# Two-layer decoder with pooling and convolution mixers, cross-attention and gated FFN

A Trainium2 kernel in Tile, and a series of changes to it. Each change is traced through the code, then its result is given.

The kernel streams 128 x 1024 weight units through the "w" tag of ten SBUF slots: `load_to` fetches a raw tile, and `split_to` makes of most units a high part on scalar and a low part on vector; the units named in `WHOLE` stay whole. `take` hands the next unit to a projection, whose three matmuls per chunk in `mm3` accumulate into PSUM banks of the "b" tag, which has seven. Two token halves and a key/value thread run as Python generators; while one issues matmuls, `background` advances norms, convolutions, attention and weight splits of all threads. The build runs under `tc.manual_schedule()`, and the class `Times` estimates when each engine is free so that the code itself chooses the order of issue.

## The inputs

The reference program's inputs, by name, type and shape:

~~~text
x_prompt: float32 [1, 1024, 1024]
x_sample: float32 [8, 8, 1024]
state_pool: float32 [1, 8, 15, 512]
state_conf: float32 [1, 8, 30, 512]
state_gconv: float32 [1, 8, 2, 1024]
state_ffn: float32 [2, 8, 2, 2816]
cache_mem_k: float32 [2, 8, 256, 4, 256]
cache_mem_v: float32 [2, 8, 256, 4, 256]
mem_prompt: float32 [1, 256, 1024]
norm_gains: float32 [2, 7, 1024]
w_in_even: float32 [1, 1024, 1536]
w_pool: float32 [1, 4, 128, 128]
pool_scale: float32 [1, 512]
conf_w: float32 [1, 31, 512]
conf_b: float32 [1, 512]
conf_ln_g: float32 [1, 512]
conf_ln_b: float32 [1, 512]
w_out_even: float32 [1, 1024, 1024]
w_in_odd: float32 [1, 1024, 3072]
gconv_w: float32 [1, 3, 1024]
w_out_odd: float32 [1, 1024, 1024]
w_mem_q: float32 [2, 1024, 1024]
w_mem_k: float32 [2, 1024, 1024]
w_mem_v: float32 [2, 1024, 1024]
w_mem_o: float32 [2, 1024, 1024]
w_ffn_gate: float32 [2, 1024, 2816]
w_ffn_up: float32 [2, 1024, 2816]
ffn_conv_w: float32 [2, 3, 2816]
ffn_conv_b: float32 [2, 2816]
w_ffn_down: float32 [2, 2816, 1024]
~~~

## The kernel

This version passes the check below. Parts that the changes do not touch are left out, as marked.

~~~python
import concourse.bass as bass
import concourse.tile as tile
from concourse import mybir
F32 = mybir.dt.float32
F32R = mybir.dt.float32r
I32 = mybir.dt.int32
AF = mybir.ActivationFunctionType
ALU = mybir.AluOpType
AX = mybir.AxisListType
P = 128
D = 1024
KC = 8
NP = 512
NS = 64
N2 = NP + NS
HB = N2 // 2
NF = 22
WINDOWS = (2, 4, 8, 16)
PB = 15
CW = 31
NH = 4
DH = 256
NM = 256
NB = 8
ZS = NS
RMS_EPS = 1e-6
LN_EPS = 1e-5
MIX_PRE, MIX_POST, X_PRE, X_POST, FFN_PRE, FFN_POST, MEM = range(7)
CONST_COLS = {}
# ... lines 30 to 39 left out
N_CONST = _lay_consts()
# ... lines 41 to 58 left out
class Times:
    FIXED = {"vector": 68, "scalar": 93, "gpsimd": 145}
    RATE = {"vector": 1.045, "scalar": 0.836, "gpsimd": 2.145}
    LATENCY = {"vector": 110, "scalar": 130, "gpsimd": 95, "tensor": 200, "dma": 0}
# ... lines 63 to 69 left out
    def ready(self, ap, engine=None, over=False):
        parts = self.written.get(ap.tensor.name)
        if not parts:
            return 0.0 if ap.space == bass.MemoryType.DRAM else float("inf")
        lo, hi = extent(ap)
        return max([t + (0 if e == engine and (over or e == "tensor") else self.LATENCY[e] + 20 * (engine == "tensor"))
                    for l, h, t, e in parts if l < hi and lo < h], default=0.0)
    def tile(self, ap, ring, n):
        r = self.rings.setdefault(ring, [])
        if len(r) == n:
            self.floor[ap.tensor.name] = self.last.get(r.pop(0), 0.0)
        r.append(ap.tensor.name)
        return ap
    def note(self, ap, t, engine):
# ... lines 84 to 88 left out
        self.last[name] = max(self.last.get(name, 0.0), t)
    def start(self, engine, outs, ins):
        t = self.free[engine]
        for a in ins:
# ... lines 93 to 98 left out
    def port(self, engine, t, ns):
# ... lines 100 to 103 left out
        return t
    def run(self, engine, ns, outs, ins, port=False):
        t = self.start(engine, outs, ins)
        if engine == "sync":
# ... lines 108 to 120 left out
    def __init__(self, tk, name):
        self.times, self.name = tk.times, name
        self.eng = getattr(tk.tc.nc, name)
# ... lines 124 to 171 left out
    def __init__(self, tk):
        for name in ("tensor", "vector", "scalar", "gpsimd", "sync"):
            setattr(self, name, Engine(tk, name))
class Slot:
    def __init__(self, tk, shape, dt, name):
        self.t = tk.S.tile(list(shape), dt, tag="s", name=name)
# ... lines 178 to 181 left out
    def __del__(self):
        self.live[self.name] -= 1
        self.freed.append(self.times.last.get(self.t.tensor.name, 0.0))
    def __getitem__(self, i):
        return self.t[i]
class Chunks:
    def __init__(self, tk, n, name):
        self.tk, self.n, self.name = tk, n, name
        self.slots = [None] * 4
    def __getitem__(self, c):
        if self.slots[c // 2] is None:
            self.slots[c // 2] = self.tk.s([P, 2, self.n], F32, self.name)
        return self.slots[c // 2][:, c % 2, :]
    def pair(self, i):
        self[2 * i]
        return self.slots[i].t
    def all(self):
        for i in range(4):
            self.pair(i)
        return self
    def clear(self):
        self.slots = [None] * 4
class Ops:
    def __init__(self, tk, n, name, made=KC):
        self.tk, self.n, self.name, self.made, self.started = tk, n, name, made, False
        self.slots = [None] * KC
    def __getitem__(self, c):
        if self.slots[c] is None:
            self.slots[c] = self.tk.s([P, 2, self.n], F32R, self.name)
        return self.slots[c].t
    def clear(self):
        self.slots = [None] * KC
# ... lines 214 to 222 left out
class Trunk:
# ... lines 224 to 235 left out
    def now(self):
        return self.times.free["tensor"]
    def idle(self, ns):
        self.times.free["tensor"] += ns
    def slack(self, engine, most=None):
        while self.times.free[engine] - self.now > (BACKLOG if most is None else most):
            yield "step"
    def after(self, *aps):
        while self.now < max(self.times.ready(a) for a in aps) + MARGIN:
            yield "step"
    def pipe(self, n, stages, cond=None, src=None):
        done = [0] * len(stages)
        times = [[0.0] * n for _ in stages]
        while done[-1] < n:
            some = False
            for i in reversed(range(len(stages))):
                c = done[i]
                if c >= n or (i and (done[i - 1] <= c or self.now < times[i - 1][c])):
                    continue
                if i + 1 < len(stages) and c - done[i + 1] >= 2:
                    continue
                engine, f = stages[i]
                if self.times.free[engine] - self.now > BACKLOG:
                    continue
                if i == 0 and (cond is not None and not cond() or src is not None and self.times.ready(src(c)) > self.now):
                    continue
                times[i][c] = self.times.free[f(c) or engine] + 100
# ... lines 263 to 265 left out
    def s(self, shape, dt, name):
        if self.count() >= NSLOT["s"]:
            raise RuntimeError("slots: %s for %s" % ({k: n for k, n in self.live.items() if n}, name))
        return Slot(self, shape, dt, name)
    def count(self):
        return sum(self.live.values())
    def room(self, n):
        return self.count() + n + max(2, sum(th.reserve + th.keep for th in self.threads)) <= NSLOT["s"]
    def tt(self, n=594, name="t"):
        return self.times.tile(self.T.tile([P, n], F32, tag="t", name=name), "t", NSLOT["t"])
    def bank(self, shape=(P, 512), name="b"):
        return self.times.tile(self.B.tile(list(shape), F32, tag="b", name=name, bufs=BANKS), "b", BANKS)
    def const(self, name, i, n=1):
        off = CONST_COLS[name][0]
        return self.cst[:, off + i:off + i + n]
    def gain(self, l, g, c):
        return self.const("gain", (l * 7 + g) * 8 + c)
    def load_to(self, i):
        while self.n_load < min(i, len(self.order)):
            w = self.times.tile(self.W.tile([P, 1024], F32, tag="w", name="wraw"), "w", NSLOT["w"])
            self.nc.sync.dma_start(w, self.t["w"][_INDEX[self.order[self.n_load]]])
            self.raw.append(w)
            self.n_load += 1
    def split_to(self, i):
        nc = self.nc
        while self.n_split < min(i, len(self.order)):
            self.load_to(self.n_split + 1)
            w = self.raw.pop(0)
            if self.order[self.n_split][0] in WHOLE:
                self.ready.append(w)
                self.n_split += 1
                continue
            hi = self.times.tile(self.W.tile([P, 1024], F32R, tag="w", name="whi"), "w", NSLOT["w"])
            nc.scalar.activation(out=hi, in_=w, func=AF.Copy)
            unit = self.order[self.n_split]
            self.n_split += 1
            if unit in self.kept:
                self.ready.append([hi, unit])
                continue
            lo = self.times.tile(self.W.tile([P, 1024], F32R, tag="w", name="wlo"), "w", NSLOT["w"])
            nc.vector.tensor_tensor(out=lo, in0=w, in1=hi.bitcast(F32), op=ALU.subtract)
            self.ready.append([hi, lo])
            if unit[0] in KEPT:
                self.kept[unit] = self.DR.tile([P, 1024], F32, name="lo_%s_%d" % unit)
                nc.gpsimd.dma_start(self.kept[unit], lo.bitcast(F32))
    def take(self, unit):
        nc = self.nc
        assert self.order[self.n_used] == unit
        self.n_used += 1
        self.split_to(self.n_used)
        while (self.n_split < self.n_used - 1 + MUST and self.raw
               and self.times.ready(self.raw[0]) <= self.now + SPLIT_BACKLOG):
            self.split_to(self.n_split + 1)
        self.load_to(self.n_used - 1 + AHEAD[0] + AHEAD[1])
        for w in self.ready[:LOW_AHEAD]:
            if isinstance(w, list) and isinstance(w[1], tuple):
                lo = self.times.tile(self.W.tile([P, 1024], F32R, tag="w", name="wlo"), "w", NSLOT["w"])
                nc.sync.dma_start(lo.bitcast(F32), self.kept[w[1]])
                w[1] = lo
        return self.ready.pop(0)
    def background(self):
        some = False
        for rank in range(3):
            if rank == 1:
                some = self.background_splits() or some
            for th, gen in [(x, g) for x in self.turn for g in x.bg if self.rank.get(g, 0) == rank]:
                while True:
                    try:
                        r = next(gen)
                    except StopIteration:
                        th.bg.remove(gen)
                        break
                    if r == "step":
                        break
                    some = True
        return some
    def background_splits(self):
        some = False
        free = self.times.free
        while (self.raw and self.n_split < self.n_used + AHEAD[0] and self.times.ready(self.raw[0]) <= self.now
               and max(free["vector"], free["scalar"]) - self.now <= SPLIT_BACKLOG):
            self.split_to(self.n_split + 1)
            some = True
        return some
# ... lines 350 to 360 left out
    def schedule(self, script):
        idle = 0
        for i, th in enumerate(script):
            self.turn = sorted(self.threads, key=lambda x: script.index(x, i) if x in script[i:] else len(script))
            phase = th.phase
            while th.phase == phase:
                if self.can_run(th):
                    th.want = next(th.gen)
                    if th.want == "phase":
                        th.want = None
# ... lines 371 to 373 left out
                    else:
                        continue
                    self.background()
                    idle = 0
                else:
                    idle = 0 if self.background() else idle + 1
                    self.idle(100)
                    if idle > 2000:
                        raise RuntimeError(
                            "stuck: %s, %s" % ([(x.name, x.phase, x.want, len(x.bg)) for x in self.threads],
                                               {k: n for k, n in self.live.items() if n}))
    def mm3(self, out, w, x, start, stop):
        nc = self.nc
        nc.tensor.matmul(out, lhsT=w[0], rhs=x[0], start=start, stop=False)
        nc.tensor.matmul(out, lhsT=w[0], rhs=x[1], start=False, stop=False)
        nc.tensor.matmul(out, lhsT=w[1], rhs=x[0], start=False, stop=stop)
    @staticmethod
    def wk(w, k):
        return w[0][:, k * P:(k + 1) * P], w[1][:, k * P:(k + 1) * P]
    def proj(self, w, xs, H):
        out = []
        for o, n in H.banks:
            b = self.bank()
            for k in range(KC):
                if xs.made <= k:
                    self.wait_made(xs, k)
                x = xs[k]
                self.mm3(b[:, :n], self.wk(w, k), (x[:, 0, o:o + n], x[:, 1, o:o + n]), k == 0, k == KC - 1)
                if k in MID:
                    self.background()
            out.append(b)
        return out
    def wait_made(self, xs, k):
        for _ in range(1000):
            self.background()
            if xs.made > k:
                return
            self.idle(100)
        raise RuntimeError("stuck at a chunk")
    def started(self, xs):
        if xs.made >= READY and self.count() + KC - xs.made <= NSLOT["s"]:
            xs.started = True
        return xs.started
    def split(self, dst, src):
        nc = self.nc
        nc.scalar.activation(out=dst[:, 0], in_=src, func=AF.Copy)
        nc.vector.tensor_tensor(out=dst[:, 1], in0=src, in1=dst[:, 0].bitcast(F32), op=ALU.subtract)
    def rstd_gen(self, acc, n, out, dim, eps):
        nc = self.nc
        offs = []
        o = 0
        while o < n:
            offs.append((o, min(P, n - o)))
            o += P
        nt = len(offs)
        yield from self.after(acc)
        ps = self.bank(name="psum_s")
        for j, (o, m) in enumerate(offs):
            o = o + m - P
            nc.tensor.matmul(ps[:, j:j + 1], lhsT=acc[:, o:o + P], rhs=self.ones[:, 0:1])
        r = self.rsqrt(ps[:, :nt], nt, dim, eps)
        yield from self.after(r)
        for o, m in self.spans(n):
            pb = self.bank(name="psum_r") if out is not None else self.norm_bank()
            for i in range(o // P, -(-(o + m) // P)):
                w = min(P, o + m - i * P)
# ... lines 440 to 445 left out
    def norm_bank(self):
        return self.times.tile(self.B.tile([P, 512], F32, tag="n", name="psum_n"), "n", 1)
    def rs(self, n):
        return self.tt(name="rs") if n > 512 else None
    @staticmethod
    def spans(n):
        return [(o, min(512, n - o)) for o in range(0, n, 512)]
    def rsqrt(self, ps, n, dim, eps):
        nc = self.nc
        v, g, r, q, y = (self.R.tile([P, 8], F32, tag=t, name=t)[:, :n] for t in ("v", "g", "r", "q", "y"))
# ... lines 456 to 474 left out
        def add():
            if c:
                nc.vector.tensor_tensor(out=acc, in0=acc, in1=sq, op=ALU.add)
# ... lines 478 to 485 left out
        def gained(c):
            hs[c] = self.tt(name="h")[:, :n]
            nc.vector.scalar_tensor_tensor(out=hs[c], in0=x[c], scalar=self.gain(l, g, c), in1=r,
                                           op0=ALU.mult, op1=ALU.mult)
            ops[c]
        def high(c):
            nc.scalar.activation(out=ops[c][:, 0], in_=hs[c], func=AF.Copy)
        def low(c):
            nc.vector.tensor_tensor(out=ops[c][:, 1], in0=hs.pop(c), in1=ops[c][:, 0].bitcast(F32), op=ALU.subtract)
            ops.made = c + 1
# ... lines 496 to 500 left out
        def square(c):
            sq[c] = acc if c == 0 else self.tt(name="sq")[:, :n]
            nc.scalar.activation(out=sq[c], in_=x[c], func=AF.Square)
        def add(c):
            s = sq.pop(c)
            if c:
                nc.vector.tensor_tensor(out=acc, in0=acc, in1=s, op=ALU.add)
        return [("scalar", square), ("vector", add)]
    def postnorm_gen(self, H, l, g, x, y, acc, y_out=None):
# ... lines 510 to 512 left out
        def gained(c):
            hs[c] = self.tt(name="h")[:, :n]
            nc.vector.scalar_tensor_tensor(out=hs[c], in0=y[c], scalar=self.gain(l, g, c), in1=r,
                                           op0=ALU.mult, op1=ALU.mult)
        def add(c):
            nc.vector.tensor_tensor(out=x[c], in0=x[c], in1=hs.pop(c), op=ALU.add)
            if y_out is not None and c % 2:
                nc.sync.dma_start(y_out[:, c - 1:c + 1, :], x.pair(c // 2))
        stages = [("vector", gained), ("vector", add)]
        acc2 = None
        if y_out is None:
            acc2 = self.tt(name="acc")[:, :n]
            stages += self.squares(acc2, x, n)
        yield from self.pipe(KC, stages)
        y.clear()
        return acc2
    def chain_gen(self, H, l, g, y, acc, l2, g2, ops, src, dst, y_out=None):
        x = Chunks(self, H.n, "x")
        while not self.room(4):
            yield "step"
        self.load_x(x, src)
# ... lines 534 to 539 left out
    def load_x(self, x, src):
        for i in range(4):
            self.nc.sync.dma_start(x.pair(i), src[:, 2 * i:2 * i + 2, :])
    def out_proj(self, th, H, name, ops, y, acc):
        nc = self.nc
        added = None
        for c in range(KC):
            w = self.take((name, c))
            banks = self.proj(w, ops, H)
            yc = y[c]
            for b, (o, n) in zip(banks, H.banks):
                nc.scalar.activation(out=yc[:, o:o + n], in_=b[:, :n], func=AF.Copy)
            added = self.square_add(acc[:, :H.n], yc, H.n, c, added)
            yield "pe"
        added()
        ops.clear()
    def even_in(self, th, H, ops, cat):
        nc = self.nc
        us = [None] * 4
        cbs = [self.s([P, 2, H.n], F32, "cb") for _ in range(2)]
        ready = [0] * 4
        L = CW - 1
        th.bg.append(self.conv_gen(H, us, cbs, ready))
        self.rank[th.bg[-1]] = CONV_RANK + H.i
        th.bg.append(self.ln_gen(H, cbs, ready, cat))
        for c in (0, 3, 2, 1):
            yield ("slots", 1)
            w = self.take(("in_even", 4 + c))
            b1 = self.proj(w, ops, H)
            yield "pe"
            w = self.take(("in_even", 8 + c))
            b2 = self.proj(w, ops, H)
            sg = self.tt(name="sg")
            for b, (o, n) in zip(b2, H.banks):
                nc.scalar.activation(out=sg[:, o:o + n], in_=b[:, :n], func=AF.Sigmoid)
            u = self.s([P, L + NP + NB * (L + 8) if H.i else L + NP], F32, "u")
            us_ = None
            if H.i == 0:
                nc.gpsimd.memset(u[:, 0:L], 0.0)
            else:
                nc.gpsimd.tensor_copy(out=u[:, 0:L], in_=self.carry_u[:, c, :])
                us_ = u[:, L + NP:].rearrange("p (b t) -> p b t", t=L + 8)
                nc.sync.dma_start(us_[:, :, 0:L], self.t["st_conf"][:, c])
            for bi, bo, n, to, kind in H.pieces:
                dst, like = u[:, L + to:L + to + n], lambda a: a
                if kind == "s":
                    dst, like = us_[:, :, L:], lambda a: a.rearrange("p (b t) -> p b t", t=8)
                nc.vector.tensor_tensor(out=dst, in0=like(b1[bi][:, bo:bo + n]), in1=like(sg[:, to:to + n]),
                                        op=ALU.mult)
            b1 = b2 = None
            if H.i == 0:
                nc.gpsimd.tensor_copy(out=self.carry_u[:, c, :], in_=u[:, NP:NP + L])
# ... lines 592 to 598 left out
        for g in range(4):
            yield ("slots", 1)
            w = self.take(("in_even", g))
            b1 = self.proj(w, ops, H)
            pls.append(self.s([P, 2, H.n], F32R, "pl"))
            self.pool_chunk(th, H, g, b1, pls)
            yield "pe"
        ops.clear()
# ... lines 607 to 611 left out
        for g in range(4):
            yield ("slots", 1)
            sc = self.const("pool_scale", g)
            x, c = pls[g], cat[g]
            for o, n in H.banks:
                b = self.bank()
                self.mm3(b[:, :n], (self.wpool[:, 0, g, :], self.wpool[:, 1, g, :]),
                         (x[:, 0, o:o + n], x[:, 1, o:o + n]), True, True)
                nc.scalar.activation(out=c[:, 0, o:o + n], in_=b[:, :n], func=AF.Copy, scale=sc)
# ... lines 621 to 626 left out
    def pool_chunk(self, th, H, g, banks, pls):
# ... lines 628 to 636 left out
        else:
            nc.gpsimd.tensor_copy(out=a[:, 0:PB], in_=self.carry_a[:, g, :])
            as3 = self.times.tile(self.T.tile([P, 3, NB, PB + 8], F32, tag="t", name="as"), "t", NSLOT["t"])
# ... lines 640 to 708 left out
    def ln_gen(self, H, cbs, ready, cat):
        nc, n = self.nc, H.n
        cb = [cbs[c // 2][:, c % 2, :] for c in range(4)]
        acc, seen = None, []
        while len(seen) < 4:
            c = [c for c in range(4) if ready[c] and c not in seen]
            if not c:
                yield "step"
                continue
            seen.append(c[0])
            if len(seen) > 1:
                last, acc = acc, acc or self.tt(name="acc")[:, :n]
                nc.vector.tensor_tensor(out=acc, in0=last or cb[seen[0]], in1=cb[c[0]], op=ALU.add)
        yield from self.after(acc)
        acc2 = self.tt(name="acc2")[:, :n]
        mus = []
        for o, m in H.banks:
            b = self.bank(name="mu")
            nc.tensor.matmul(b[:, :m], lhsT=self.ones, rhs=acc[:, o:o + m])
            mus.append(b)
        def centre(c):
            for b, (o, m) in zip(mus, H.banks):
                nc.vector.scalar_tensor_tensor(out=cb[c][:, o:o + m], in0=b[:, :m], scalar=-1.0 / 512,
                                               in1=cb[c][:, o:o + m], op0=ALU.mult, op1=ALU.add)
        yield from self.pipe(4, [("vector", centre)] + self.squares(acc2, cb, n))
        r = yield from self.rstd_gen(acc2, n, self.rs(n), 512, LN_EPS)
        def scale(c):
            nc.vector.tensor_tensor(out=cb[c], in0=cb[c], in1=r, op=ALU.mult)
        def silu(c):
            nc.scalar.activation(out=cb[c], in_=cb[c], func=AF.Silu, scale=self.const("ln_g", c),
                                 bias=self.const("ln_b", c))
            nc.scalar.activation(out=cat[4 + c][:, 0], in_=cb[c], func=AF.Copy)
        def low(c):
            nc.vector.tensor_tensor(out=cat[4 + c][:, 1], in0=cb[c], in1=cat[4 + c][:, 0].bitcast(F32),
                                    op=ALU.subtract)
        yield from self.pipe(4, [("vector", scale), ("scalar", silu), ("vector", low)], lambda: self.room(1))
        cbs.clear()
    def taps(self, ext, cv, n, ws, bias=None):
        nc = self.nc
        if bias is None:
            nc.scalar.activation(out=cv[:, :n], in_=ext[:, 0:n], func=AF.Copy, scale=ws[0])
        else:
            nc.scalar.activation(out=cv[:, :n], in_=ext[:, 0:n], func=AF.Identity, scale=ws[0], bias=bias)
        for j in (1, 2):
            nc.vector.scalar_tensor_tensor(out=cv[:, :n], in0=ext[:, j:j + n], scalar=ws[j], in1=cv[:, :n],
                                           op0=ALU.mult, op1=ALU.add)
    def ext_prefix(self, H, ext, carry, c, st):
        nc = self.nc
        if H.i == 0:
            nc.gpsimd.memset(ext[:, 0:2], 0.0)
        else:
            nc.gpsimd.tensor_copy(out=ext[:, 0:2], in_=carry[:, c, :])
            nc.gpsimd.tensor_copy(out=ext[:, 514:594].rearrange("p (b t) -> p b t", t=10)[:, :, 0:2],
                                  in_=st[:, c, :].rearrange("p (b t) -> p b t", t=2))
# ... lines 763 to 770 left out
    def ext_views(self, H, ext, sh):
        out = []
        for bi, bo, n, to, kind in H.pieces:
            if kind == "p":
                out.append((bi, slice(bo, bo + n), slice(to, to + n), ext[:, sh + to:sh + to + n], lambda a: a))
            else:
                v = ext[:, 514:594].rearrange("p (b t) -> p b t", t=10)[:, :, sh:sh + 8]
                out.append((bi, slice(bo, bo + n), slice(to, to + n), v,
                            lambda a: a.rearrange("p (b t) -> p b t", t=8)))
        return out
    def odd_in(self, th, H, ops, yv):
        nc = self.nc
        ne = NP if H.i == 0 else 592
        st = outc = None
        if H.i == 1:
            st = self.times.tile(self.T.tile([P, 8, 16], F32, tag="t", name="st_g"), "t", NSLOT["t"])
            nc.sync.dma_start(st, self.t["st_gconv"])
            outc = self.times.tile(self.T.tile([P, 8, 18], F32, tag="t", name="out_g"), "t", NSLOT["t"])
        for c in range(8):
            th.reserve = 9 - c
            w = self.take(("in_odd", c))
            bx = self.proj(w, ops, H)
            xs = self.tt(name="xin")
            for b, (o, n) in zip(bx, H.banks):
                nc.scalar.activation(out=xs[:, o:o + n], in_=b[:, :n], func=AF.Copy)
            yield "pe"
            w = self.take(("in_odd", 16 + c))
            bc = self.proj(w, ops, H)
            ext = self.tt(name="ext")
            self.ext_prefix(H, ext, self.carry_g, c, st)
            for bi, bs, ts, v, like in self.ext_views(H, ext, 2):
                nc.vector.tensor_tensor(out=v, in0=like(bc[bi][:, bs]), in1=like(xs[:, ts]), op=ALU.mult)
            self.ext_states(H, ext, self.carry_g, c, outc)
            cv = self.tt(name="cv")
            self.taps(ext, cv, ne, [self.const("gconv_w", c * 3 + j) for j in range(3)])
            yield "pe"
            yield ("slots", 1)
            w = self.take(("in_odd", 8 + c))
            bb = self.proj(w, ops, H)
            z = self.tt(name="z")[:, :H.n]
            for bi, bs, ts, v, like in self.ext_views(H, cv, 0):
                nc.vector.tensor_tensor(out=like(z[:, ts]), in0=like(bb[bi][:, bs]), in1=v, op=ALU.mult)
            self.split(yv[c], z)
            if c == 7:
                ops.clear()
                th.reserve = 0
# ... lines 817 to 819 left out
    def kv_thread(self, th):
        nc = self.nc
        mem = [self.s([P, 4, NM], F32, "mem") for _ in range(2)]
        for i in range(2):
            nc.sync.dma_start(mem[i].t, self.t["mem"][:, 4 * i:4 * i + 4, :])
            self.load_to(i + 1)
        todo, made, normed = [], [], []
        def chunk(c):
            return mem[c // 4][:, c % 4, :]
        def norm_gen():
            acc = self.tt(name="acc")[:, :NM]
            yield from self.pipe(KC, self.squares(acc, [chunk(c) for c in range(KC)], NM), src=chunk)
            rm = yield from self.rstd_gen(acc, NM, self.tt(name="rm"), D, RMS_EPS)
            def scaled(c):
                nc.vector.tensor_tensor(out=chunk(c), in0=chunk(c), in1=rm, op=ALU.mult)
                normed.append(c)
            yield from self.pipe(KC, [("vector", scaled)])
        def op_gen(l, ops):
            while len(normed) < KC:
                yield "step"
            def gained(c):
                nc.scalar.activation(out=ops[c], in_=chunk(c), func=AF.Copy, scale=self.gain(l, MEM, c))
                made.append(l)
            yield from self.pipe(KC, [("scalar", gained)], src=chunk)
        def out_gen():
            for l in range(2):
                for kind in "kv":
                    for c in range(KC):
                        while not todo:
                            yield "step"
                        yield from self.after(todo[0])
# ... lines 851 to 866 left out
        for l in range(2):
# ... lines 868 to 871 left out
            if l == 0:
                th.bg += [norm_gen(), out_gen()]
                yield "phase"
            yield ("wait", lambda: l in made)
            for kind in "kv":
                for c in range(KC):
                    yield ("wait", lambda: len(todo) < 4)
                    w = self.take(("%s%d" % (kind, l), c))
                    b = self.bank()
                    for k in range(KC):
                        yield ("wait", lambda: made.count(l) > k)
                        nc.tensor.matmul(b[:, :NM], lhsT=w[:, k * P:(k + 1) * P], rhs=mops[l][k], start=k == 0,
                                         stop=k == KC - 1)
# ... lines 885 to 914 left out
    def softmax(self, bank, pr, nt, m=P):
        nc = self.nc
        sc = DH ** -0.5
        mx = self.R.tile([P, 4], F32, tag="mx", name="mx")[:m]
        nc.vector.tensor_reduce(out=mx[:, :nt], in_=bank, axis=AX.X, op=ALU.max, negate=True)
        nc.vector.tensor_scalar(out=mx[:, :nt], in0=mx[:, :nt], scalar1=sc, scalar2=None, op0=ALU.mult)
        sm = self.R.tile([P, 4], F32, tag="sm", name="sm")[:m]
# ... lines 922 to 928 left out
    def free(self, n):
        while self.count() + n > NSLOT["s"]:
            yield "step"
# ... lines 932 to 959 left out
    def outputs_gen(self, l, pr, o):
        nc = self.nc
        for h in range(NH):
            while h not in pr:
                yield "step"
            yield from self.free(3)
# ... lines 966 to 970 left out
            for kc in range(2):
                yield from self.slack("vector")
                b = self.bank()
                for j in range(4):
                    nc.tensor.transpose(b[:, j * P:(j + 1) * P], p[:, j, kc * P:(kc + 1) * P], self.ident)
# ... lines 976 to 979 left out
            yield from self.after(pts[0].t, pts[1].t)
            for dc in range(2):
                yield from self.slack("scalar")
                b = self.bank()
                for kc in range(2):
                    self.mm3(b, (v[:, 0, kc, dc * P:(dc + 1) * P], v[:, 1, kc, dc * P:(dc + 1) * P]),
                             (pts[kc][:, 0, :], pts[kc][:, 1, :]), kc == 0, kc == 1)
                nc.scalar.activation(out=o[2 * h + dc][:, :NP], in_=b, func=AF.Copy)
                yield
            v = pts = None
    def attention_gen(self, th, l, H, q, done, out):
# ... lines 991 to 996 left out
        for gens in parts:
            while gens:
                some = False
                for g in list(gens):
                    try:
                        some = next(g) is None or some
                    except StopIteration:
                        gens.remove(g)
                        some = True
                if not some:
                    yield "step"
                else:
                    yield
        th.keep = 0
        def high(c):
            nc.scalar.activation(out=out[c][:, 0], in_=q[c], func=AF.Copy)
        def low(c):
            nc.vector.tensor_tensor(out=out[c][:, 1], in0=q[c], in1=out[c][:, 0].bitcast(F32), op=ALU.subtract)
        yield from self.pipe(KC, [("scalar", high), ("vector", low)], lambda: self.room(1), src=lambda c: q[c])
    def attend(self, th, H, l, ops, out):
        nc = self.nc
        q, done = Chunks(self, H.n, "q"), [0]
        th.keep = KEEP
        th.bg.append(self.attention_gen(th, l, H, q, done, out))
        self.rank[th.bg[-1]] = ATT_RANK
        for h in range(NH):
            yield ("slots", 1)
            for dc in range(2):
                w = self.take(("q%d" % l, 2 * h + dc))
                banks = self.proj(w, ops, H)
                for b, (o, n) in zip(banks, H.banks):
                    nc.scalar.activation(out=q[2 * h + dc][:, o:o + n], in_=b[:, :n], func=AF.Copy)
                if dc == 0:
                    yield "pe"
            done[0] = h + 1
            if h == NH - 1:
                ops.clear()
            yield "phase"
        yield "bg"
    def ffn(self, th, H, l, ops, ys, acc, last=None):
        nc = self.nc
        ne = NP if H.i == 0 else 592
        st = outc = None
        if H.i == 1:
            st = self.times.tile(self.T.tile([P, NF, 16], F32, tag="t", name="st_f"), "t", NSLOT["t"])
            nc.sync.dma_start(st, self.t["st_ffn"][l])
            outc = self.times.tile(self.T.tile([P, NF, 18], F32, tag="t", name="out_f"), "t", NSLOT["t"])
        zs = {}
        def down(f0):
            z = [zs.pop(f0), zs.pop(f0 + 1)]
            if f0 == NF - 2 and last is not None:
                ws = [self.take(("down%d" % l, f0 + i)) for i in range(2)]
                for o, n in H.banks:
                    added = None
                    for c in range(KC):
                        b = self.bank()
                        for i in range(2):
                            self.mm3(b[:, :n], self.wk(ws[c // 4], (c % 4) * 2 + i),
                                     (z[i][:, 0, o:o + n], z[i][:, 1, o:o + n]), i == 0, i == 1)
                        yc = ys[c][:, o:o + n]
# ... lines 1057 to 1063 left out
            added = None
            for c in range(KC):
                if c % 4 == 0:
                    w = self.take(("down%d" % l, f0 + c // 4))
                for o, n in H.banks:
                    b = self.bank()
                    for i in range(2):
                        self.mm3(b[:, :n], self.wk(w, (c % 4) * 2 + i), (z[i][:, 0, o:o + n], z[i][:, 1, o:o + n]),
                                 i == 0, i == 1)
                    if f0 == 0:
                        nc.scalar.activation(out=ys[c][:, o:o + n], in_=b[:, :n], func=AF.Copy)
                    else:
                        nc.vector.tensor_tensor(out=ys[c][:, o:o + n], in0=ys[c][:, o:o + n], in1=b[:, :n],
                                                op=ALU.add)
                if f0 == NF - 2:
                    added = self.square_add(acc[:, :H.n], ys[c], H.n, c, added)
                if c == 3:
                    yield "pe"
            if added:
                added()
            yield "pe"
        for f in range(NF):
            th.reserve = max(0, 4 - len(zs)) + (4 if f < 3 else 0)
            w = self.take(("gate%d" % l, f))
            bg_ = self.proj(w, ops, H)
            ext = self.tt(name="ext")
            self.ext_prefix(H, ext, self.carry_f, f, st)
            for bi, bs, ts, v, like in self.ext_views(H, ext, 2):
                nc.scalar.activation(out=v, in_=like(bg_[bi][:, bs]), func=AF.Copy)
            self.ext_states(H, ext, self.carry_f, f, outc)
            cv = self.tt(name="cv")
            self.taps(ext, cv, ne, [self.const("ffn_w", (l * NF + f) * 3 + j) for j in range(3)],
                      self.const("ffn_b", l * NF + f))
            nc.scalar.activation(out=cv[:, :ne], in_=cv[:, :ne], func=AF.Silu)
            yield "pe"
            yield ("slots", 1)
            w = self.take(("up%d" % l, f))
            bu = self.proj(w, ops, H)
            z = self.tt(name="z")[:, :H.n]
            for bi, bs, ts, v, like in self.ext_views(H, cv, 0):
                nc.vector.tensor_tensor(out=like(z[:, ts]), in0=like(bu[bi][:, bs]), in1=v, op=ALU.mult)
            zs[f] = self.s([P, 2, H.n], F32R, "z")
            self.split(zs[f], z)
            yield "phase"
            if f % 2 == 0 and f > 0:
                if f == 2:
                    yield ("slots", 4)
                    ys.all()
                yield from down(f - 2)
                yield "phase"
        ops.clear()
        th.reserve = 0
        yield from down(NF - 2)
        if H.i == 1:
            nc.gpsimd.dma_start(self.t["o_ffn"][l], outc)
    def half_thread(self, th, H):
        def chunks(name):
            return Chunks(self, H.n, name)
        def ops(name):
            return Ops(self, H.n, name)
# ... lines 1124 to 1169 left out
                def last(o, n):
                    return self.last_gen(H, y, acc, x, o, n, self.t["y%d" % H.i])
# ... lines 1172 to 1180 left out
        def gained(c):
            hs[c] = self.tt(name="h")[:, :n]
            nc.vector.scalar_tensor_tensor(out=hs[c], in0=y[c][:, o:o + n], scalar=self.gain(1, FFN_POST, c),
                                           in1=r, op0=ALU.mult, op1=ALU.mult)
        def add(c):
            xc = x[c][:, o:o + n]
            nc.vector.tensor_tensor(out=xc, in0=xc, in1=hs.pop(c), op=ALU.add)
            if c % 2:
                nc.sync.dma_start(y_out[:, c - 1:c + 1, o:o + n], x.pair(c // 2)[:, :, o:o + n])
        yield from self.pipe(KC, [("vector", gained), ("vector", add)])
    def run(self):
        nc, t = self.nc, self.t
        C = self.C
        self.cst = C.tile([P, N_CONST], F32, name="cst")
        nc.scalar.dma_start(self.cst, t["consts"])
        self.ident = self.const("ident", 0, P)
        self.ones = C.tile([P, P], F32, name="ones")
        nc.vector.memset(self.ones, 1.0)
        self.zero = C.tile([P, 1], F32, name="zero")
        nc.vector.memset(self.zero, 0.0)
        first = C.tile([P, 1], F32, name="first")
        nc.scalar.activation(out=first, in_=self.zero, func=AF.Square)
        self.carry_u = C.tile([P, 4, CW - 1], F32, name="carry_u")
        self.carry_a = C.tile([P, 4, PB], F32, name="carry_a")
        self.carry_g = C.tile([P, 8, 2], F32, name="carry_g")
        self.carry_f = C.tile([P, NF, 2], F32, name="carry_f")
        self.wp = C.tile([P, 4, P], F32, name="wp")
# ... lines 1208 to 1226 left out
SCRIPT = """
# ... lines 1228 to 1245 left out
def phases(thread):
    if thread == "k":
        return [[]] + [[("%s%d" % (n, l), c + i) for i in range(2)] for l in range(2) for n in "kv" for c in range(0, 8, 2)]
    return [[]] + layer_units(0) + layer_units(1)
class Samples:
    def __init__(self, tk, l, o):
        self.tk, self.l, self.o = tk, l, o
        self.raw, self.parts, self.pr = {}, {}, {}
        self.order = [(kind, h, i) for h in range(NH) for kind in "kv" for i in range(4)]
# ... lines 1255 to 1261 left out
    def diagonal(z, part):
        return z.t.rearrange("p (b n) -> p b n", n=2 * ZS + 8)[:, :, part * ZS:part * ZS + 8]
# ... lines 1264 to 1269 left out
    def load(self, job):
        kind, h, i = job
        t = self.tk.s([P, 1024], F32, "cache")
        self.tk.nc.sync.dma_start(t.t, self.tk.t["cache_" + kind][self.l, h, i])
        self.raw[job] = t
# ... lines 1275 to 1281 left out
    def loader(self):
        tk = self.tk
        jobs, raw = list(self.order), []
        while jobs or raw:
# ... lines 1286 to 1294 left out
            else:
                yield "step"
    def product(self, kind, h, zs, banks):
        tk = self.tk
        for i in range(4):
# ... lines 1300 to 1316 left out
    def rows(self, b, out):
        nc = self.tk.nc
        lo = self.tk.tt(name="slo")[:NS, :256]
        nc.scalar.activation(out=lo, in_=b[NS:, :256], func=AF.Copy)
        nc.vector.tensor_tensor(out=out, in0=b[:NS, :256], in1=lo, op=ALU.add)
# ... lines 1322 to 1365 left out
CUT_AHEAD = 1
AHEAD = (3, 2)
CACHE_AHEAD = 1
CACHE_ROOM = 4
KEEP = 3
SPLIT_BACKLOG = 1500
MUST = 3
MARGIN = 0
CONV_ORDER = (0, 3, 2, 1)
READY = 2
KEPT = ("in_even", "out_even", "q0", "o0")
LOW_AHEAD = 3
WHOLE = ("k0", "v0", "k1", "v1")
CONV_RANK, ATT_RANK = 1, 1
BACKLOG = 2000
CONV_BACKLOG = 2000
MID = (1, 3, 5)
BANKS = 7
# ... lines 1384 to 1390 left out
_INDEX = {u: i for i, u in enumerate(_units())}
N_UNITS = len(_INDEX)
IN_SHAPES = {
# ... lines 1394 to 1398 left out
OUT_SHAPES = {
# ... lines 1400 to 1403 left out
def build(tc, t):
    from contextlib import ExitStack
    with ExitStack() as ctx:
        C = ctx.enter_context(tc.tile_pool(name="c", bufs=1))
        R = ctx.enter_context(tc.tile_pool(name="r", bufs=2))
        S = ctx.enter_context(tc.tile_pool(name="s", bufs=NSLOT["s"]))
        T = ctx.enter_context(tc.tile_pool(name="t", bufs=NSLOT["t"]))
        W = ctx.enter_context(tc.tile_pool(name="w", bufs=NSLOT["w"]))
        B = ctx.enter_context(tc.tile_pool(name="b", bufs=1, space=bass.MemoryType.PSUM))
        DR = ctx.enter_context(tc.tile_pool(name="d", bufs=1, space=bass.MemoryType.DRAM))
        with tc.manual_schedule():
            k = Trunk(tc, t, (S, T, W, B, C, R))
            k.DR = DR
            k.kd = [DR.tile([P, KC, NM], F32, name="kd%d" % l) for l in range(2)]
            k.vd = [DR.tile([2, P, D], F32, name="vd%d" % l) for l in range(2)]
            k.xd = [DR.tile([P, KC, h.n], F32, name="xd%d" % h.i) for h in k.halves]
            k.run()
NSLOT = {"s": 30, "t": 11, "w": 10}
def lay_out(inp):
    import numpy as np
    i = {k: np.asarray(v) for k, v in inp.items()}
    def units(w):
        m = w.shape[1] // P
        return w.reshape(8, P, m, P).transpose(2, 1, 0, 3).reshape(m, P, 1024)
    def pairs(w):
        return w.reshape(NF // 2, 2, P, 2, 4, P).transpose(0, 3, 2, 4, 1, 5).reshape(NF, P, 1024)
# ... lines 1430 to 1440 left out
    def cm(a):
        n, d = a.shape
        return a.T.reshape(d // P, P, n).transpose(1, 0, 2)
# ... lines 1444 to 1449 left out
    def st(a):
        b, n, ch = a.shape
        return a.transpose(2, 0, 1).reshape(ch // P, P, b, n).transpose(1, 0, 2, 3)
# ... lines 1453 to 1460 left out
    def ch(a):
        c = a.shape[-1] // P
        return np.moveaxis(a.reshape(a.shape[:-1] + (c, P)), -1, 0)
# ... lines 1464 to 1480 left out
    def tm(a):
        return a.transpose(2, 1, 0).reshape(a.shape[2], -1)
# ... lines 1483 to 1485 left out
    def sp(a):
        return tm(a)[None]
    def ss(a):
        return a.transpose(2, 3, 1, 0).reshape(a.shape[2], a.shape[3], -1)
# ... lines 1490 to 1500 left out
def kernel(**inputs):
# ... lines 1502 to 1506 left out
    for n, s in IN_SHAPES.items():
        assert arrays[n].shape == tuple(s), (n, arrays[n].shape, s)
        t[n] = nc.dram_tensor(n, s, mybir.dt.from_np(arrays[n].dtype), kind="ExternalInput").ap()
    for n, s in OUT_SHAPES.items():
        t[n] = nc.dram_tensor(n, s, F32, kind="ExternalOutput").ap()
# ... lines 1512 to 1516 left out
~~~

## The check

Each version is built for the chip and then run in the instruction-level simulator with its race detector on. The run must end, and the outputs must be finite and agree with the reference within bounds. A version can fail by a data race (a PSUM bank conflict among them), a semaphore race, a deadlock, NaN or inf, wrong values, a read of memory that it has not written, or a refusal by the build. The simulator fills memory that was never written with NaN and refuses most reads of bytes that still belong to an earlier tile. Tile gives a tile its slot at its first write; tiles of one tag take their slots in the order in which the code first writes them, while other ready work may be reordered; a deadlock over slots is found when the kernel is built.

## Change 1, to the kernel above

~~~diff
--- before.py
+++ after.py
@@ -308,7 +308,7 @@
             if unit[0] in KEPT:
                 self.kept[unit] = self.DR.tile([P, 1024], F32, name="lo_%s_%d" % unit)
                 nc.gpsimd.dma_start(self.kept[unit], lo.bitcast(F32))
-    def take(self, unit):
+    def take(self, unit, held=0):
         nc = self.nc
         assert self.order[self.n_used] == unit
         self.n_used += 1
@@ -403,6 +403,22 @@
                     self.background()
             out.append(b)
         return out
+    def proj_two(self, units, xs, H):
+        if xs.made == KC:
+            for u in units:
+                yield self.proj(self.take(u), xs, H)
+            return
+        ws = [self.take(u) for u in units]
+        outs = [[self.bank() for _ in H.banks] for _ in units]
+        for k in range(KC):
+            if xs.made <= k:
+                self.wait_made(xs, k)
+            x = xs[k]
+            for w, banks in zip(ws, outs):
+                for b, (o, n) in zip(banks, H.banks):
+                    self.mm3(b[:, :n], self.wk(w, k), (x[:, 0, o:o + n], x[:, 1, o:o + n]), k == 0, k == KC - 1)
+                self.background()
+        yield from outs
     def wait_made(self, xs, k):
         for _ in range(1000):
             self.background()
@@ -564,11 +580,10 @@
         th.bg.append(self.ln_gen(H, cbs, ready, cat))
         for c in (0, 3, 2, 1):
             yield ("slots", 1)
-            w = self.take(("in_even", 4 + c))
-            b1 = self.proj(w, ops, H)
+            two = self.proj_two([("in_even", 4 + c), ("in_even", 8 + c)], ops, H)
+            b1 = next(two)
             yield "pe"
-            w = self.take(("in_even", 8 + c))
-            b2 = self.proj(w, ops, H)
+            b2 = next(two)
             sg = self.tt(name="sg")
             for b, (o, n) in zip(b2, H.banks):
                 nc.scalar.activation(out=sg[:, o:o + n], in_=b[:, :n], func=AF.Sigmoid)
@@ -788,14 +803,13 @@
             outc = self.times.tile(self.T.tile([P, 8, 18], F32, tag="t", name="out_g"), "t", NSLOT["t"])
         for c in range(8):
             th.reserve = 9 - c
-            w = self.take(("in_odd", c))
-            bx = self.proj(w, ops, H)
+            two = self.proj_two([("in_odd", c), ("in_odd", 16 + c)], ops, H)
+            bx = next(two)
             xs = self.tt(name="xin")
             for b, (o, n) in zip(bx, H.banks):
                 nc.scalar.activation(out=xs[:, o:o + n], in_=b[:, :n], func=AF.Copy)
             yield "pe"
-            w = self.take(("in_odd", 16 + c))
-            bc = self.proj(w, ops, H)
+            bc = next(two)
             ext = self.tt(name="ext")
             self.ext_prefix(H, ext, self.carry_g, c, st)
             for bi, bs, ts, v, like in self.ext_views(H, ext, 2):
@@ -1021,9 +1035,9 @@
         self.rank[th.bg[-1]] = ATT_RANK
         for h in range(NH):
             yield ("slots", 1)
+            two = self.proj_two([("q%d" % l, 2 * h + dc) for dc in range(2)], ops, H)
             for dc in range(2):
-                w = self.take(("q%d" % l, 2 * h + dc))
-                banks = self.proj(w, ops, H)
+                banks = next(two)
                 for b, (o, n) in zip(banks, H.banks):
                     nc.scalar.activation(out=q[2 * h + dc][:, o:o + n], in_=b[:, :n], func=AF.Copy)
                 if dc == 0:
@@ -1084,8 +1098,8 @@
             yield "pe"
         for f in range(NF):
             th.reserve = max(0, 4 - len(zs)) + (4 if f < 3 else 0)
-            w = self.take(("gate%d" % l, f))
-            bg_ = self.proj(w, ops, H)
+            two = self.proj_two([("gate%d" % l, f), ("up%d" % l, f)], ops, H)
+            bg_ = next(two)
             ext = self.tt(name="ext")
             self.ext_prefix(H, ext, self.carry_f, f, st)
             for bi, bs, ts, v, like in self.ext_views(H, ext, 2):
@@ -1097,8 +1111,7 @@
             nc.scalar.activation(out=cv[:, :ne], in_=cv[:, :ne], func=AF.Silu)
             yield "pe"
             yield ("slots", 1)
-            w = self.take(("up%d" % l, f))
-            bu = self.proj(w, ops, H)
+            bu = next(two)
             z = self.tt(name="z")[:, :H.n]
             for bi, bs, ts, v, like in self.ext_views(H, cv, 0):
                 nc.vector.tensor_tensor(out=like(z[:, ts]), in0=like(bu[bi][:, bs]), in1=v, op=ALU.mult)
~~~

The change adds `proj_two`, which takes two weight units together and interleaves their matmuls over `k` while `xs` is incomplete, and uses it in four projections. Two things are to be checked: whether every "w" tile written by `take` or `background_splits` gets a slot while both units in `ws` are held, and whether "b" tiles allocated by `self.background()` never need a bank still held in `outs`.

Call the two units A and B and the next ones C to F. After the second `take`, `n_used` counts B: its `while` can reach `n_used - 1 + MUST`, unit D, and `load_to` reaches `n_used + 4`, unit F. The pairs of A to D fill 8 slots and the raw tiles of E and F fill 2, which is all ten. `background_splits` in the loop still admits E by `self.n_split < self.n_used + AHEAD[0]`; its guards look at arrival and backlog, not slots. The `whi` of E is an eleventh tile.

The pairs of A and B come free after their `k == 7` matmuls, issued later in the loop. C, D and both raw tiles are read later or by this split. The path starts with `xs.made < KC`, and later chunks' `high(c)` queue behind the waiting activation on scalar, whose order of issue `tc.manual_schedule()` fixes as written. Split, chunks, matmuls and release wait in a circle.

The banks play no part: `outs` needs at most four of seven.

Verdict: it deadlocks.

Result: the version deadlocked.

~~~text
DeadlockException: Deadlock detected!
Tile whi_243 (needed by I-244, InstActivation from kernel.py::165) is waiting for a slot of tag 'w' of pool 'w' (bufs=10); all of that tag's slots are held by whi_178, whi_192, whi_198, whi_204, wlo_180, wlo_194, wlo_200, wlo_206, wraw_190, wraw_210.
If the tiles on a line above must be live at the same time, raise bufs= for their tag or give some of them another tag.
  line 1525, in kernel: with tile.TileContext(nc) as tc:
~~~

## Change 2, to the kernel above

This one passes the check and is taken as given; later changes start from it.

~~~diff
--- before.py
+++ after.py
@@ -308,15 +308,15 @@
             if unit[0] in KEPT:
                 self.kept[unit] = self.DR.tile([P, 1024], F32, name="lo_%s_%d" % unit)
                 nc.gpsimd.dma_start(self.kept[unit], lo.bitcast(F32))
-    def take(self, unit):
+    def take(self, unit, held=0):
         nc = self.nc
         assert self.order[self.n_used] == unit
         self.n_used += 1
         self.split_to(self.n_used)
-        while (self.n_split < self.n_used - 1 + MUST and self.raw
+        while (self.n_split < self.n_used - held - 1 + MUST and self.raw
                and self.times.ready(self.raw[0]) <= self.now + SPLIT_BACKLOG):
             self.split_to(self.n_split + 1)
-        self.load_to(self.n_used - 1 + AHEAD[0] + AHEAD[1])
+        self.load_to(self.n_used - held - 1 + AHEAD[0] + AHEAD[1])
         for w in self.ready[:LOW_AHEAD]:
             if isinstance(w, list) and isinstance(w[1], tuple):
                 lo = self.times.tile(self.W.tile([P, 1024], F32R, tag="w", name="wlo"), "w", NSLOT["w"])
@@ -403,6 +403,24 @@
                     self.background()
             out.append(b)
         return out
+    def proj_two(self, units, xs, H):
+        if xs.made == KC:
+            for u in units:
+                yield self.proj(self.take(u), xs, H)
+            return
+        ws = [self.take(u, i) for i, u in enumerate(units)]
+        self.n_used -= len(units) - 1
+        outs = [[self.bank() for _ in H.banks] for _ in units]
+        for k in range(KC):
+            if xs.made <= k:
+                self.wait_made(xs, k)
+            x = xs[k]
+            for w, banks in zip(ws, outs):
+                for b, (o, n) in zip(banks, H.banks):
+                    self.mm3(b[:, :n], self.wk(w, k), (x[:, 0, o:o + n], x[:, 1, o:o + n]), k == 0, k == KC - 1)
+                self.background()
+        self.n_used += len(units) - 1
+        yield from outs
     def wait_made(self, xs, k):
         for _ in range(1000):
             self.background()
@@ -564,11 +582,10 @@
         th.bg.append(self.ln_gen(H, cbs, ready, cat))
         for c in (0, 3, 2, 1):
             yield ("slots", 1)
-            w = self.take(("in_even", 4 + c))
-            b1 = self.proj(w, ops, H)
+            two = self.proj_two([("in_even", 4 + c), ("in_even", 8 + c)], ops, H)
+            b1 = next(two)
             yield "pe"
-            w = self.take(("in_even", 8 + c))
-            b2 = self.proj(w, ops, H)
+            b2 = next(two)
             sg = self.tt(name="sg")
             for b, (o, n) in zip(b2, H.banks):
                 nc.scalar.activation(out=sg[:, o:o + n], in_=b[:, :n], func=AF.Sigmoid)
@@ -788,14 +805,13 @@
             outc = self.times.tile(self.T.tile([P, 8, 18], F32, tag="t", name="out_g"), "t", NSLOT["t"])
         for c in range(8):
             th.reserve = 9 - c
-            w = self.take(("in_odd", c))
-            bx = self.proj(w, ops, H)
+            two = self.proj_two([("in_odd", c), ("in_odd", 16 + c)], ops, H)
+            bx = next(two)
             xs = self.tt(name="xin")
             for b, (o, n) in zip(bx, H.banks):
                 nc.scalar.activation(out=xs[:, o:o + n], in_=b[:, :n], func=AF.Copy)
             yield "pe"
-            w = self.take(("in_odd", 16 + c))
-            bc = self.proj(w, ops, H)
+            bc = next(two)
             ext = self.tt(name="ext")
             self.ext_prefix(H, ext, self.carry_g, c, st)
             for bi, bs, ts, v, like in self.ext_views(H, ext, 2):
@@ -1021,9 +1037,9 @@
         self.rank[th.bg[-1]] = ATT_RANK
         for h in range(NH):
             yield ("slots", 1)
+            two = self.proj_two([("q%d" % l, 2 * h + dc) for dc in range(2)], ops, H)
             for dc in range(2):
-                w = self.take(("q%d" % l, 2 * h + dc))
-                banks = self.proj(w, ops, H)
+                banks = next(two)
                 for b, (o, n) in zip(banks, H.banks):
                     nc.scalar.activation(out=q[2 * h + dc][:, o:o + n], in_=b[:, :n], func=AF.Copy)
                 if dc == 0:
@@ -1084,8 +1100,8 @@
             yield "pe"
         for f in range(NF):
             th.reserve = max(0, 4 - len(zs)) + (4 if f < 3 else 0)
-            w = self.take(("gate%d" % l, f))
-            bg_ = self.proj(w, ops, H)
+            two = self.proj_two([("gate%d" % l, f), ("up%d" % l, f)], ops, H)
+            bg_ = next(two)
             ext = self.tt(name="ext")
             self.ext_prefix(H, ext, self.carry_f, f, st)
             for bi, bs, ts, v, like in self.ext_views(H, ext, 2):
@@ -1097,8 +1113,7 @@
             nc.scalar.activation(out=cv[:, :ne], in_=cv[:, :ne], func=AF.Silu)
             yield "pe"
             yield ("slots", 1)
-            w = self.take(("up%d" % l, f))
-            bu = self.proj(w, ops, H)
+            bu = next(two)
             z = self.tt(name="z")[:, :H.n]
             for bi, bs, ts, v, like in self.ext_views(H, cv, 0):
                 nc.vector.tensor_tensor(out=like(z[:, ts]), in0=like(bu[bi][:, bs]), in1=v, op=ALU.mult)
~~~

## Change 3, on top of change 2

~~~diff
--- before.py
+++ after.py
@@ -1037,9 +1037,9 @@
         self.rank[th.bg[-1]] = ATT_RANK
         for h in range(NH):
             yield ("slots", 1)
-            two = self.proj_two([("q%d" % l, 2 * h + dc) for dc in range(2)], ops, H)
             for dc in range(2):
-                banks = next(two)
+                w = self.take(("q%d" % l, 2 * h + dc))
+                banks = self.proj(w, ops, H)
                 for b, (o, n) in zip(banks, H.banks):
                     nc.scalar.activation(out=q[2 * h + dc][:, o:o + n], in_=b[:, :n], func=AF.Copy)
                 if dc == 0:
~~~

In `attend`, each `q` unit is again taken and projected singly with `take` and `proj`, while the other callers keep `proj_two`. Two things are to be checked: whether `n_used` and `self.ready` stand at the next `q` unit at each `take`, and whether `self.background()`, run inside `proj` for incomplete `ops`, requests no "w" or "b" slot whose release depends on that projection's later matmuls.

Each `take` raises `n_used` by one and pops one entry of `self.ready`. In `proj_two` the interleaved path lowers `n_used` by one and raises it again before `yield from outs`; the other path takes each unit as it is asked for. `even_in`, `odd_in` and `ffn` each call `next(two)` twice, so both units are counted on either path. `attend` then takes `2 * h` and `2 * h + 1` in that order, the same two units that its pair listed, and the assertion in `take` holds.

With `held` at 0, `take` loads to `n_used + 4`, and `background_splits` goes to `n_used + 3`. At the peak the current pair fills 2 slots, two pairs ahead 4, two raw tiles 2, and the new high and low parts 2: ten. Hence no split waits for the current unit's later matmuls.

A projection fills at most two of seven banks, and the activations that empty them are issued before the next `take`. Five remain for `background`, one more pair than the interleaved path of `proj_two` left here, so the `q` projections ask no more of "b" than in the version it starts from.

Verdict: it passes the check.

Result: the version passed the check.

## Change 4, on top of change 2

~~~diff
--- before.py
+++ after.py
@@ -313,10 +313,10 @@
         assert self.order[self.n_used] == unit
         self.n_used += 1
         self.split_to(self.n_used)
-        while (self.n_split < self.n_used - held - 1 + MUST and self.raw
+        while (self.n_split < self.n_used - 1 + MUST and self.raw
                and self.times.ready(self.raw[0]) <= self.now + SPLIT_BACKLOG):
             self.split_to(self.n_split + 1)
-        self.load_to(self.n_used - held - 1 + AHEAD[0] + AHEAD[1])
+        self.load_to(self.n_used - 1 + AHEAD[0] + AHEAD[1])
         for w in self.ready[:LOW_AHEAD]:
             if isinstance(w, list) and isinstance(w[1], tuple):
                 lo = self.times.tile(self.W.tile([P, 1024], F32R, tag="w", name="wlo"), "w", NSLOT["w"])
~~~

The change drops `held` from the split and load limits in `take`, leaving the argument unused, while `proj_two` still lowers `n_used` during its loop. Two things are to be checked: whether the tiles that the second `take` splits and loads fit the ten "w" slots beside both units in `ws`, and whether `background_splits` inside the loop needs no slot that those units hold.

Call the pair A and B and the next units C to F. The second `take` has `n_used` at B, so it may split to D and loads to F. Its own writes fit: if it splits D, pairs A to C, raw tiles D and E and D's two parts make ten, and F then gets the slot of D's raw tile. Its `while`, however, stops at a raw tile not due within `SPLIT_BACKLOG`, while `load_to` brings F in regardless. No matmul stands between the two takes to let D arrive.

In the loop `n_used` is back at A, and `background_splits` admits C and D. When it splits D, pairs A, B and C hold 6 slots, raw D, E and F hold 3, and D's high part takes the tenth. D's `wlo` finds none.

A and B come free after their `k == 7` matmuls, issued later; C, D's high part and the raw tiles have readers here or later. Missing chunks' `low(c)` queue behind this subtraction on vector, whose order of issue `tc.manual_schedule()` fixes as written, so the matmuls cannot finish and the circle closes.

Verdict: it deadlocks.

Result: the version deadlocked.

~~~text
DeadlockException: Deadlock detected!
Tile wlo_3125 (needed by I-3126, InstTensorTensor from kernel.py::165) is waiting for a slot of tag 'w' of pool 'w' (bufs=10); all of that tag's slots are held by whi_2946, whi_2996, whi_3094, whi_3123, wlo_2948, wlo_2998, wlo_3096, wraw_3002, wraw_3045, wraw_3047.
If the tiles on a line above must be live at the same time, raise bufs= for their tag or give some of them another tag.
  line 1527, in kernel: with tile.TileContext(nc) as tc:
~~~
